# A change to a kernel

A Trainium2 kernel in Tile. Each change is traced through the code before it is run; then its result is given, and at the end why.

## The inputs

From the reference program:

~~~python
D_MODEL = 1024
BATCH = 1
SEQ = 256
DEPTH = 2
BLOCK_Q = 128
DIFF_HEADS = 4
DIFF_QK_DIM = 32
DIFF_V_DIM = 64
FOX_HEADS = 6
FOX_HEAD_DIM = 64
MLA_HEADS = 6
MLA_Q_RANK = 256
MLA_KV_RANK = 128
MLA_NOPE_DIM = 64
MLA_ROPE_DIM = 32
MLA_V_DIM = 64
ROPE_THETA = 10000.0
REL_BUCKETS = 32
REL_MAX_DIST = 128
DIFF_WIDTH = DIFF_HEADS * DIFF_V_DIM
FOX_WIDTH = FOX_HEADS * FOX_HEAD_DIM
MLA_WIDTH = MLA_HEADS * MLA_V_DIM
MIX_WIDTH = DIFF_WIDTH + FOX_WIDTH + MLA_WIDTH
IN_SIZES = (
    DIFF_HEADS * 2 * DIFF_QK_DIM,
    DIFF_HEADS * 2 * DIFF_QK_DIM,
    DIFF_WIDTH,
    FOX_WIDTH,
    FOX_WIDTH,
    FOX_WIDTH,
    FOX_HEADS,
    MLA_Q_RANK,
    MLA_KV_RANK,
    MLA_ROPE_DIM,
)
IN_WIDTH = sum(IN_SIZES)
IN_OFFSETS = tuple(int(o) for o in np.cumsum(IN_SIZES)[:-1])
D_FF_DENSE = 2816
N_EXPERTS = 8
TOP_K = 2
D_FF_EXPERT = 3584
N_DENSE = (DEPTH + 1) // 2
N_MOE = DEPTH // 2
NORM_EPS = 1e-6
kernel_name = "hymba_style_diff_fox_mla_moe_trunk"
~~~

The reference program's inputs, by name, type and shape:

~~~text
x: float32 [1, 256, 1024]
c: float32 [1, 1024]
w_ada: float32 [2, 1024, 6144]
b_ada: float32 [2, 6144]
attn_norm: float32 [2, 1024]
ffn_norm: float32 [2, 1024]
w_in: float32 [2, 1024, 2342]
b_forget: float32 [2, 6]
diff_lambda: float32 [2, 4, 32]
diff_subln: float32 [2, 64]
rel_bias: float32 [32, 4]
mla_q_norm: float32 [2, 256]
mla_kv_norm: float32 [2, 128]
w_uq: float32 [2, 256, 576]
w_ukv: float32 [2, 128, 768]
w_out: float32 [2, 1024, 1024]
ffn_w_gate: float32 [1, 1024, 2816]
ffn_w_up: float32 [1, 1024, 2816]
ffn_w_down: float32 [1, 2816, 1024]
router_w: float32 [1, 1024, 8]
moe_w_gate: float32 [1, 8, 1024, 3584]
moe_w_up: float32 [1, 8, 1024, 3584]
moe_w_down: float32 [1, 8, 3584, 1024]
final_norm: float32 [1024]
~~~

## The kernel

This version passes the check below. Parts that the changes do not touch are left out, as marked.

~~~python
import math
from contextlib import ExitStack, nullcontext
import concourse.bass as bass
import concourse.tile as tile
from concourse import mybir
from concourse._compat import with_exitstack
F32 = mybir.dt.float32
F32R = mybir.dt.float32r
BF = mybir.dt.bfloat16
I32 = mybir.dt.int32
AF = mybir.ActivationFunctionType
OP = mybir.AluOpType
AX = mybir.AxisListType
P = 128
D = 1024
KD = 8
S = 256
DEPTH = 2
EPS = 1e-6
FF = 2816
NE = 8
FE = 3584
NEG = -1e30
C_ID, C_ONE, C_GT, C_LT, C_IOTA, C_JLT, C_COS, C_SIN, C_MASK, C_N = 0, 128, 256, 384, 512, 640, 768, 832, 896, 1024
# ... lines 25 to 30 left out
):
    nc = tc.nc
    pe, act, dve, pool, sync = nc.tensor, nc.scalar, nc.vector, nc.gpsimd, nc.sync
    cpool = ctx.enter_context(tc.tile_pool(name="cpool", bufs=1))
    rawp = ctx.enter_context(tc.tile_pool(name="rawp", bufs=5))
    smp = ctx.enter_context(tc.tile_pool(name="smp", bufs=4))
    gfp = ctx.enter_context(tc.tile_pool(name="gfp", bufs=1))
    wkp = ctx.enter_context(tc.tile_pool(name="wkp", bufs=2))
    bigp = ctx.enter_context(tc.tile_pool(name="bigp", bufs=1))
    dramp = ctx.enter_context(tc.tile_pool(name="dramp", bufs=1, space=bass.MemoryType.DRAM))
    pmm = ctx.enter_context(tc.tile_pool(name="pmm", bufs=2, space=bass.MemoryType.PSUM))
    ptp = ctx.enter_context(tc.tile_pool(name="ptp", bufs=2, space=bass.MemoryType.PSUM))
    st2 = ExitStack()
    pdn = st2.enter_context(tc.tile_pool(name="pdn", bufs=4, space=bass.MemoryType.PSUM))
    st0 = ExitStack()
    whp = st0.enter_context(tc.tile_pool(name="whp", bufs=4, side="right"))
    wlp = st0.enter_context(tc.tile_pool(name="wlp", bufs=4, side="right"))
    modp = st0.enter_context(tc.tile_pool(name="modp", bufs=1, side="right"))
    mixp = st0.enter_context(tc.tile_pool(name="mixp", bufs=1, side="right"))
    st1 = ExitStack()
    accp = st1.enter_context(tc.tile_pool(name="accp", bufs=1, side="right"))
    def mm_bank():
        return pmm.tile([P, 512], F32, tag="mm", name="mm")
    def tp_bank():
        return ptp.tile([P, 512], F32, tag="tp", name="tp")
    def dn_bank():
        return pdn.tile([P, 512], F32, tag="dn", name="dn")
    cst = cpool.tile([P, C_N], F32, name="cst")
    c8 = cpool.tile([KD, P], F32, name="c8")
    sync.dma_start(c8, c.rearrange("b (k p) -> (b k) p", p=P))
    sync.dma_start(cst[:, 0:2 * P], cst_d[:, 0:2 * P])
    X = cpool.tile([P, 2, D], F32, name="X")
    ident = cst[:, C_ID:C_ID + P]
# ... lines 64 to 67 left out
    ahead = cst[:, C_JLT:C_JLT + 128].rearrange("p (t e j) -> p t e j", t=2, e=8)
    cos2 = cst[:, C_COS:C_COS + 64].rearrange("p (t r) -> p t r", t=2)
    sin2 = cst[:, C_SIN:C_SIN + 64].rearrange("p (t r) -> p t r", t=2)
    onesr = cpool.tile([P, P], F32R, name="onesr")
    act.copy(onesr, ones)
    rows_d = dramp.tile([6, D], F32, name="rows_d")
    mhalf = cpool.tile([P, 16], F32, name="mhalf")
    pool.memset(mhalf, -0.5)
    raw_state = {"pools": [rawp], "i": 0}
    def raw_tile():
        if hook.get("small"):
            return rawf.tile([P, 1024], F32, tag="rawf", name="rawf")
        ps = raw_state["pools"]
        t = ps[raw_state["i"] % len(ps)].tile([P, 2048], F32, tag="raw", name="raw")
        raw_state["i"] += 1
        return t
    pre = []
    def load_w(src, a, n, ahead=False):
        if pre and not ahead and not hook.get("small"):
            offset, v = pre.pop(0)
            assert offset == src.offset
            return v
        t = raw_tile()
        v = t[:, :a * n].rearrange("p (a n) -> p a n", a=a)
        sync.dma_start(v, src)
        return v
    hook = {"tick": None, "pool": 192}
    marks = {}
    queue = []
    def after(order, e):
        return tc.issue_after(marks[order[e]]) if e in order else nullcontext()
    def split(raw, a, n):
        hi = whp.tile([P, 1024], F32R, tag="hi", name="hi")
        lo = wlp.tile([P, 1024], F32R, tag="lo", name="lo")
# ... lines 102 to 113 left out
    def halves(raws):
        for k0, src, a, n in raws:
            step = max(1, 1024 // n)
            rv = None if hook.get("small") else load_w(src, a, n)
            for i in range(0, a, step):
                m = min(step, a - i)
                hv, lv = split(load_w(src[:, i:i + m], m, n) if rv is None else rv[:, i:i + m], m, n)
                yield [(k0 + i + j, hv[:, j], lv[:, j]) for j in range(m)]
                if hook["tick"] and i == 0:
                    hook["tick"]()
    def mm3(ps, xh, xl, wh, wl, start, stop):
        pe.matmul(ps, xh, wh, start=start, stop=False)
        pe.matmul(ps, xl, wh, start=False, stop=False)
        pe.matmul(ps, xh, wl, start=False, stop=stop)
    def rsqrt_mean(ss, n, inv):
        v = smp.tile([P, 16], F32, tag="rs_v", name="rs_v")[:, :n]
        y = smp.tile([P, 16], F32, tag="rs_y", name="rs_y")[:, :n]
        pool.tensor_scalar(v, ss, inv, EPS, op0=OP.mult, op1=OP.add)
        pool.tensor_tensor(y, v, mhalf[:, :n], op=OP.pow)
        return y
    def rsqrt_sum(ss):
        v = smp.tile([P, 1], F32, tag="rq_v", name="rq_v")
        y = smp.tile([P, 1], F32, tag="rq_y", name="rq_y")
        pool.tensor_scalar(v, ss[:, 0:1], ss[:, 1:2], 1.0 / D, op0=OP.add, op1=OP.mult)
        marks["pool"] = pool.tensor_tensor(y, v, mhalf[:, :1], op=OP.pow).ins
        return y
    NS = 582
    sm_t = modp.tile([P, DEPTH, NS], F32, name="sm_t")
    lam_t = cpool.tile([P, DEPTH, 4], F32, name="lam_t")
    small = []
    def small_prep():
        sync.dma_start(sm_t.rearrange("p l n -> p (l n)"), small_d.to_broadcast([P, DEPTH * NS]))
        for l in range(DEPTH):
            lam = lam_t[:, l, 2:3]
            gsub = sm_t[:, l, 384:448]
            small.append((sm_t[:, l, 0:256], sm_t[:, l, 256:384], gsub, sm_t[:, l, 448:454], lam))
# ... lines 150 to 166 left out
    c_act = cpool.tile([P, KD], F32, name="c_act")
    dve.tensor_copy(c_act, cps[:, :KD])
    NAMES = ["sh_a", "G_a", "g_a", "sh_f", "G_f", "g_f"]
    mod = {}
    def bc_load(src, n):
        r = raw_tile()[:, :n]
        sync.dma_start(r, src.to_broadcast([P, n]))
        return r
    def row_tile(nm):
        if nm == "g_f":
            return gfp.tile([P, D], F32, tag="g_f", name=nm)
        return modp.tile([P, D], F32, tag=nm if nm[0] == "g" else nm[0], name=nm)
    def gain_row(l, nm):
        return bc_load((attn_norm if nm == "G_a" else ffn_norm)[l:l + 1, :], D)
    def mod_row(l, i, banks, gain=None):
        nm = NAMES[i]
        t = row_tile(nm)
        if nm[0] == "G" and gain is None:
            gain = gain_row(l, nm)
        for h in range(2):
            cs = slice(512 * h, 512 * h + 512)
            if gain is not None:
                dve.scalar_tensor_tensor(t[:, cs], banks[h], 1.0, gain[:, cs], op0=OP.add, op1=OP.mult)
            else:
                act.copy(t[:, cs], banks[h])
        mod[l, nm] = t
    def sum_rows(acc, exact=False):
        banks = []
# ... lines 195 to 205 left out
    def spill_row(l, i, acc, banks):
        gain = None
        if NAMES[i][0] == "G":
            gain = raw_tile()[0:1, :D]
            sync.dma_start(gain, ffn_norm[l:l + 1, :])
        for h in range(2):
            cs = slice(512 * h, 512 * h + 512)
            if gain is not None:
                dve.scalar_tensor_tensor(acc[0:1, cs], banks[h][0:1, :], 1.0, gain[:, cs], op0=OP.add, op1=OP.mult)
            else:
                act.copy(acc[0:1, cs], banks[h][0:1, :])
        act.dma_start(rows_d[i:i + 1, :], acc[0:1, :])
    def fetch_row(l, i):
        t = row_tile(NAMES[i])
        sync.dma_start(t, rows_d[i:i + 1, :].to_broadcast([P, D]))
        mod[l, NAMES[i]] = t
    def ada_acc(l, i):
        acc = accp.tile([P, D], F32, tag="acc", name="acc", bufs=2)
        pool.memset(acc, 0.0)
        sync.dma_start(acc[0:1, :], b_ada[l:l + 1, D * i:D * i + D])
        wv = w_ada[l].rearrange("(k p) n -> p k n", p=P)
        for k in range(0, KD, 2):
            raw = load_w(wv[:, k:k + 2, D * i:D * i + D], 2, D)
            for j in range(2):
                ck = c_act[:, k + j:k + j + 1]
                dve.scalar_tensor_tensor(acc, raw[:, j], ck, acc, op0=OP.mult, op1=OP.add)
            yield acc
    def ada_seq(todo, spill=()):
        wait = []
        def close():
            l0, i0, a0 = wait.pop(0)
            if (l0, i0) in spill:
                spill_row(l0, i0, a0, sum_rows(a0))
            else:
                mod_row(l0, i0, sum_rows(a0, not spill))
        for l, i in todo:
            for n, acc in enumerate(ada_acc(l, i)):
                if n == 1 and wait:
                    close()
                yield
            wait.append((l, i, acc))
        yield
        close()
    def run_all(g):
        r = None
        for r in g:
            pass
        return r
    class Norm:
        def __init__(self, sh, G):
            self.sh, self.G, self.late = sh, G, None
            self.h = [wkp.tile([P, D], F32, tag="h", name="h") for _ in range(2)]
            self.ss = [smp.tile([P, 2], F32, tag="ss", name="ss") for _ in range(2)]
# ... lines 259 to 273 left out
        def prescale(self):
            for t in range(2):
                for h in range(2):
                    cs = slice(512 * h, 512 * h + 512)
                    act.activation(self.h[t][:, cs], X[:, t, cs], AF.Square, accum_out=self.ss[t][:, h:h + 1])
                pool.tensor_scalar(self.ss[t][:, 0:1], self.ss[t][:, 0:1], D * EPS, None, op0=OP.add)
                r = rsqrt_sum(self.ss[t])
                act.activation(self.h[t], X[:, t], AF.Copy, scale=r)
        def finish_half(self, q):
            if q == 0:
                self.T = (bigp.tile([P, KD, S], F32R, tag="xT_hi", name="xT_hi"), bigp.tile([P, KD, S], F32R, tag="xT_lo", name="xT_lo"))
            cs = slice(512 * q, 512 * q + 512)
            pool.tensor_mul(self.h[1][:, cs], self.h[1][:, cs], self.G[:, cs])
            dve.tensor_mul(self.h[0][:, cs], self.h[0][:, cs], self.G[:, cs])
            e = dve.tensor_add(self.h[0][:, cs], self.h[0][:, cs], self.sh[:, cs]).ins
            self.turn(0, q)
            with tc.issue_after(e):
                dve.tensor_add(self.h[1][:, cs], self.h[1][:, cs], self.sh[:, cs])
            self.turn(1, q)
        def turn(self, t, q):
            b = tp_bank().rearrange("p (k n) -> p k n", k=4)
            for k in range(4):
                pe.transpose(b[:, k], self.h[t][:, 512 * q + k * P:512 * q + (k + 1) * P], ident)
            hv, lv = (self.T[i][:, 4 * q:4 * q + 4, t * P:(t + 1) * P] for i in range(2))
            marks["act"] = act.copy(hv, b).ins
            marks["dve"] = dve.tensor_sub(lv, b, hv).ins
        def finish(self, t):
            if t == 0:
                self.T = (bigp.tile([P, KD, S], F32R, tag="xT_hi", name="xT_hi"), bigp.tile([P, KD, S], F32R, tag="xT_lo", name="xT_lo"))
            h = self.h[t]
            if t == 1 and self.late:
                self.late()
            r = rsqrt_sum(self.ss[t])
            for q in range(2):
                cs = slice(512 * q, 512 * q + 512)
                dve.scalar_tensor_tensor(h[:, cs], h[:, cs], r, self.sh[:, cs], op0=OP.mult, op1=OP.add)
                self.turn(t, q)
        def finish_both(self):
            self.T = (bigp.tile([P, KD, S], F32R, tag="xT_hi", name="xT_hi"), bigp.tile([P, KD, S], F32R, tag="xT_lo", name="xT_lo"))
# ... lines 313 to 332 left out
    def gemm_part(banks, hT, raws, n, done, blk=1):
# ... lines 334 to 346 left out
    def gemm_group(hT, raws, n, blk=1):
        banks = [mm_bank() for _ in range(2)]
        gemm_part(banks, hT, raws, n, 0, blk)
        return banks
    def in_cols(l, c0, n):
        win = w_in[l].rearrange("(k p) n -> p k n", p=P)
        return [(4 * i, win[:, 4 * i:4 * i + 4, c0:c0 + n], 4, n) for i in range(2)]
    COLS_E, COLS_A = (1920, 422), (0, 512)
    BM = accp.tile([P, 4, 384], F32, name="BM")
    W = 4 * 384
    scr = dramp.tile([P, W], F32, name="scr")
    def bm_build():
        t = accp.tile([P, D], F32, tag="acc", name="oh", bufs=2)
        oh, rbb = t[0:33, 0:384], t[0:33, 512:1024].rearrange("p (h n) -> p h n", h=4)
        pool.dma_start(oh, oh_d)
        rb = smp.tile([33, 4], F32, name="rb", bufs=1)
        pool.dma_start(rb, rb_d)
        pool.tensor_copy(rbb, rb[:, :, None].to_broadcast([33, 4, P]))
        for h in range(4):
            b = tp_bank()
            pe.matmul(b[:, :384], rbb[:, h], oh, start=True, stop=True)
            act.copy(BM[:, h], b[:, :384])
    def bm_store():
        with tc.issue_after(marks["act"]):
            act.dma_start(scr, BM.rearrange("p h i -> p (h i)"))
    def bm_load():
        src = bass.AP(tensor=scr.tensor, offset=scr.offset + 127, ap=[[W - 1, P], [384, 4], [1, S]])
        sync.dma_start(BM[:, :, 0:S], src)
        pool.tensor_copy(BM[:, :, S:384], BM[:, :, P:S])
    def startup(nrm):
        brow = mixp.tile([1, D], F32, tag="mT_lo", name="brow")
        act.dma_start(brow, b_ada[0:1, 0:D])
        cb = mixp.tile([P, KD, P], F32, tag="mT_hi", name="cb")
        dve.tensor_copy(cb, c_act[:, :, None].to_broadcast([P, KD, P]))
        acc = modp.tile([P, D], F32, tag="ga", name="acc0")
        dve.memset(acc, 0.0)
        act.dma_start(acc[0:1, :], b_ada[0:1, D:2 * D])
        gain = accp.tile([P, D], F32, tag="acc", name="gain", bufs=2)
# ... lines 385 to 421 left out
    def mixer(l, hT, after_fox, after_E=None, begun=None):
        lam_init = 0.8 - 0.6 * math.exp(-0.3 * l)
        mT = (mixp.tile([P, KD, S], F32R, tag="mT_hi", name="mT_hi"), mixp.tile([P, KD, S], F32R, tag="mT_lo", name="mT_lo"))
        with ExitStack() as st:
            ap = st.enter_context(tc.tile_pool(name=f"att{l}", bufs=1, side="right"))
            pp = st.enter_context(tc.tile_pool(name=f"prob{l}", bufs=2, side="right"))
            def wcols(c0, n):
                return in_cols(l, c0, n)
            identb = ap.tile([P, P], BF, name="identb")
            pool.tensor_copy(identb, ident)
            maskb = ap.tile([P, P], BF, name="maskb")
            pool.tensor_copy(maskb, cst[:, C_MASK:C_MASK + P])
            gq, gkv, gsub, bfg, lam = small[l]
            def pair_T(nat, hd, h0):
                o = ap.tile([P, 4, S], F32, tag="qkT", name="qkT", bufs=2)
                for t in range(2):
                    tb = tp_bank().rearrange("p (k n) -> p k n", k=4)
                    for k in range(4):
                        pe.transpose(tb[:hd, k], nat[:, t, 6 * (k // 2) + h0 + k % 2, :], ident)
                    (act.copy if t else dve.tensor_copy)(o[:hd, :, t * P:(t + 1) * P], tb[:hd])
                return o
            def probs(l1, l0, scale, p=None):
                mx = smp.tile([P, 4], F32, tag="mx", name="mx")
# ... lines 445 to 447 left out
                if p is None:
                    p = pp.tile([P, 2, 384], F32, tag="p", name="p")
                rs = smp.tile([P, 4], F32, tag="rs", name="rs")
# ... lines 451 to 453 left out
                ri = smp.tile([P, 4], F32, tag="ri", name="ri")
                dve.reciprocal(ri, rs)
                return p, ri
            def transpose_p(p, eng):
                tb = tp_bank().rearrange("p (k n) -> p k n", k=4)
                for i in range(3):
                    pe.transpose(tb[:, i], p[:, i * P:(i + 1) * P], ident)
                pt = pp.tile([P, 3, P], F32, tag="pt", name="pt", bufs=2)
                (act.copy if eng or l == 0 else dve.tensor_copy)(pt, tb[:, 0:3])
                return pt
# ... lines 464 to 478 left out
            def pair_V(p, v, h0, chunk):
                pts = [transpose_p(p[:, j], j) for j in range(2)]
                ob = dn_bank()
                for j in range(2):
                    o = ob[64 * j:64 * j + 64, 0:256]
                    pe.matmul(o[:, 0:128], v[:, 0, h0 + j], pts[j][:, 2], start=True, stop=True)
                    pe.matmul(o[:, 128:256], v[:, 0, h0 + j], pts[j][:, 0], start=True, stop=False)
                    pe.matmul(o[:, 128:256], v[:, 1, h0 + j], pts[j][:, 1], start=False, stop=True)
                act.copy(mT[0][:, chunk], ob[:, 0:256])
                marks["mla"] = dve.tensor_sub(mT[1][:, chunk], ob[:, 0:256], mT[0][:, chunk]).ins
            def pairs(nat, hd, v, chunk, scale, mid=None):
                ps = []
                for u in range(3):
                    ps.append(pair_S(pair_T(nat, hd, 2 * u), hd, scale))
                    if mid and u == 0:
                        mid()
                    if u:
                        pair_V(ps[u - 1], v(), 2 * (u - 1), chunk + u - 1)
                pair_V(ps[2], v(), 4, chunk + 2)
# ... lines 498 to 510 left out
            qk_m = ap.tile([P, 2 * 13 * 96], F32, tag="nat", name="qk_m").rearrange("p (t h d) -> p t h d", t=2, h=13)
            v_m = ap.tile([P, 2, 6, 64], F32, tag="v", name="v_m")
            cT = ap.tile([P, 1024], F32, tag="dqk", name="cT")[:, :3 * S].rearrange("p (k n) -> p k n", k=3)
            zf = ap.tile([P, 2, 6], F32, name="zf")
            for t in range(2):
                b = bE[t]
                cn = wkp.tile([P, D], F32, tag="h", name="cn")
                ss = smp.tile([P, 2], F32, tag="ss2", name="ss2")
# ... lines 519 to 529 left out
            for t in range(2):
# ... lines 531 to 540 left out
                rt = wkp.tile([P, D], F32, tag="h", name="rt")
# ... lines 542 to 550 left out
            az = ap.tile([P, 2, 6], F32, name="az")
            lf = ap.tile([P, 2, 6], F32, name="lf")
# ... lines 553 to 562 left out
            fG = ap.tile([P, 2, 6], F32, name="fG")
# ... lines 564 to 571 left out
            dqk = ap.tile([P, 1024], F32, tag="dqk", name="dqk").rearrange("p (t n) -> p t n", t=2)
            for t in range(2):
                (act.copy if t or l == 0 else dve.tensor_copy)(dqk[:, t], bA[t])
            dT = ap.tile([P, 4, S], F32, name="dT")
# ... lines 576 to 581 left out
            dv = ap.tile([P, 2, 4, 64], F32, name="dv")
            f_qk = ap.tile([P, 2 * 13 * 96], F32, tag="nat", name="f_qk")[:, :2 * 12 * 65].rearrange("p (t h d) -> p t h d", t=2, h=12)
# ... lines 584 to 589 left out
            def diff_S(h):
                lt = pp.tile([P, 2, 384], F32, tag="p", name="lt")
# ... lines 592 to 599 left out
                rl = smp.tile([P, 4], F32, tag="rl", name="rl")
# ... lines 601 to 607 left out
            def diff_V(p, h):
                pt = transpose_p(p[:, 0], h % 2)
                pe.matmul(dps[:, 0, h], pt[:, 2], dv[:, 0, h], start=True, stop=True)
                pe.matmul(dps[:, 1, h], pt[:, 0], dv[:, 0, h], start=True, stop=False)
                pe.matmul(dps[:, 1, h], pt[:, 1], dv[:, 1, h], start=False, stop=True)
# ... lines 613 to 623 left out
            od = ap.tile([P, 1024], F32, tag="dqk", name="od")[:, :512].rearrange("p (h d) -> p h d", h=8)
            osq = wkp.tile([P, D], F32, tag="h", name="osq")[:, :512].rearrange("p (h d) -> p h d", h=8)
            act.activation(osq, dps, AF.Square)
            dve.tensor_mul(od, dps, gsub[:, None, :].to_broadcast([P, 8, 64]))
            v8 = smp.tile([P, 8], F32, tag="v8", name="v8")
# ... lines 629 to 631 left out
            def diff_T():
                tb = tp_bank().rearrange("p (k n) -> p k n", k=2)
                for t in range(2):
                    for k in range(2):
                        pe.transpose(tb[:, k, t * P:(t + 1) * P], od[:, 4 * t + 2 * k:4 * t + 2 * k + 2, :].rearrange("p h d -> p (h d)"), ident)
                act.copy(mT[0][:, 0:2], tb)
                dve.tensor_sub(mT[1][:, 0:2], tb, mT[0][:, 0:2])
            fv = ap.tile([P, 2, 6, 64], F32, tag="v", name="fv")
            def get_fv():
                if "fv" not in mod:
                    mod["fv"] = 1
                    bD = gemm_group(hT, wcols(1536, 384), 384)
                    for t in range(2):
                        (act.copy if t else dve.tensor_copy)(fv[:, t], bD[t][:, 0:384].rearrange("p (h d) -> p h d", h=6))
                return fv
# ... lines 647 to 650 left out
    def out_proj(l, mT, nrm, between=None):
# ... lines 652 to 682 left out
        if l:
            nrm.finish_both()
    def in_srcs(w, c0, n):
        return [(4 * i, w[:, 4 * i:4 * i + 4, c0:c0 + n], 4, n) for i in range(2)]
    def gate_up(fp, xT, T, wg, wu, c0, n, blk=1, need=None):
        gs, ub = [], []
        for which, w in ((0, wg), (1, wu)):
# ... lines 690 to 704 left out
            for t in range(T):
                if which == 0:
                    a = fp.tile([P, 512], F32, tag=f"a{t}", name="a")
# ... lines 708 to 712 left out
    def down_srcs(wd, r0, n, step=2):
        raws = []
        for j in range(0, n // P, step):
            m = min(step, n // P - j)
            raws.append((j, wd[r0 + j * P:r0 + (j + m) * P, :].rearrange("(k p) n -> p k n", p=P), m, D))
        return raws
    def act_T(fp, gs, T, n):
        J = n // P
        hi = fp.tile([P, 4, T * P], F32R, tag="aT_hi", name="aT_hi")
        lo = fp.tile([P, 4, T * P], F32R, tag="aT_lo", name="aT_lo")
        for t in range(T):
            tb = tp_bank().rearrange("p (k n) -> p k n", k=4)
            for j in range(J):
                pe.transpose(tb[:, j], gs[t][:, j * P:(j + 1) * P], ident)
            act.copy(hi[:, :J, t * P:(t + 1) * P], tb[:, :J])
            dve.tensor_sub(lo[:, :J, t * P:(t + 1) * P], tb[:, :J], hi[:, :J, t * P:(t + 1) * P])
        return hi, lo
    def down(aT, T, raws, banks, J, start, stop):
        blk = 3 if stop and T > 1 else 2 if stop else 1
        hs = halves(raws)
# ... lines 733 to 743 left out
    def swiglu_stream(fp, jobs, on_done, between=None, blk0=1):
        pend = None
        banks = {}
        def finish(p):
            aT, T, raws, n, first, last, key = p
            if first:
                banks[key] = [[dn_bank() for _ in range(2)] for _ in range(T)]
            down(aT, T, raws, banks[key], n // P, first, last)
            if last:
                on_done(key, banks.pop(key))
# ... lines 754 to 764 left out
    def ticker(gen, per):
        acc = [0.0]
        def tick():
            acc[0] += per
            while acc[0] >= 1:
                acc[0] -= 1
                next(gen, None)
        hook["tick"] = tick
        return gen
# ... lines 774 to 783 left out
    with tc.tile_pool(name="ffn", bufs=2, side="right") as fp:
        wg = ffn_w_gate[0].rearrange("(k p) n -> p k n", p=P)
        wu = ffn_w_up[0].rearrange("(k p) n -> p k n", p=P)
        jobs = []
        c0 = 0
        ws = [512] * 4 + [384] * 2
        for i, n in enumerate(ws):
            jobs.append((None, hT, 2, wg, wu, ffn_w_down[0], c0, n, i == 0, i == len(ws) - 1, 0))
            c0 += n
        ada = ticker(ada_seq([(1, 4), (1, 5)] + [(1, 0), (1, 1), (0, 5), (1, 2)], [(1, 4), (1, 5)]), 0.72)
        box = []
        def ffn_done(key, banks):
            hook["tick"] = None
            n = Norm(mod[1, "sh_a"], mod[1, "G_a"])
            for t in range(2):
                for h in range(2):
                    n.part(t, h, banks[t][h], mod[0, "g_f"])
                n.finish(t)
            box.append(n)
        swiglu_stream(fp, jobs, ffn_done, None, blk0=2)
        hT = box[0].T
    before = ada
    ada = ada_seq([(1, 3)])
    def rows_1():
        run_all(ada)
        for i in (4, 5):
            fetch_row(1, i)
# ... lines 811 to 814 left out
    mp = ctx.enter_context(tc.tile_pool(name="moe", bufs=1))
    Hn = (mp.tile([P, 2, D], F32R, name="H_hi"), mp.tile([P, 2, D], F32R, name="H_lo"))
    rw = mp.tile([P, KD, NE], F32, name="rw")
    pool.dma_start(rw, router_w[0].rearrange("(k p) e -> p k e", p=P))
    trib = mp.tile([P, 2, P], BF, name="trib")
    dve.tensor_copy(trib[:, 0], tri_lt)
    dve.tensor_copy(trib[:, 1], ones)
    fold = mp.tile([2 * NE, NE], F32, name="fold")
    dve.tensor_add(fold, ident[:2 * NE, 0:NE], ident[:2 * NE, NE:2 * NE])
    rwr = mp.tile([P, KD, 2 * NE], F32R, name="rwr")
    raw2 = ctx.enter_context(tc.tile_pool(name="raw2", bufs=4, reuse_waits="tile"))
    def split_router():
        with tc.issue_after(marks["sq"]):
            act.copy(rwr[:, :, 0:NE], rw)
        with tc.issue_after(marks["gain"]):
            dve.tensor_sub(rwr[:, :, NE:2 * NE], rw, rwr[:, :, 0:NE])
    out_proj(1, mT, nrm, split_router)
    hT = nrm.T
    st0.close()
    raw3 = ctx.enter_context(tc.tile_pool(name="raw3", bufs=5, reuse_waits="tile"))
    raw_state.update(pools=[raw2] * 4 + [rawp] * 5 + [raw3] * 5, i=0)
    sel = mp.tile([P, 2, NE], BF, name="sel")
    comb = mp.tile([P, 2, NE], F32, name="comb")
    pos = mp.tile([P, 2, NE], F32, name="pos")
    lb = tp_bank()
    for k in range(KD):
        pe.matmul(lb[0:2 * NE, 0:S], rwr[:, k], hT[0][:, k], start=(k == 0), stop=False)
    for k in range(KD):
        pe.matmul(lb[0:NE, 0:S], rwr[:, k, 0:NE], hT[1][:, k], start=False, stop=(k == KD - 1))
    lT = mp.tile([2 * NE, S], F32, name="lT")
    marks["lT"] = act.copy(lT, lb[0:2 * NE, 0:S]).ins
    lb = tp_bank()
    for t in range(2):
        pe.matmul(lb[:, NE * t:NE * t + NE], lT[:, t * P:(t + 1) * P], fold, start=True, stop=True)
    lg = mp.tile([P, 2, NE], F32, name="lg")
    dve.tensor_copy(lg, lb[:, 0:2 * NE].rearrange("p (t e) -> p t e", t=2))
    gt = mp.tile([P, 2, NE, NE], F32, name="gt")
    dve.tensor_sub(gt, lg[:, :, None, :].to_broadcast([P, 2, NE, NE]), lg[:, :, :, None].to_broadcast([P, 2, NE, NE]))
    dve.tensor_tensor(gt, gt, ahead, op=OP.is_ge)
    rank = mp.tile([P, 2, NE], F32, name="rank")
    dve.reduce_sum(rank, gt, axis=AX.X)
    marks["sel"] = dve.tensor_scalar(sel, rank, 1.5, None, op0=OP.is_lt).ins
    pb = tp_bank()
    pe.matmul(pb[:, 0:8], trib[:, 0], sel[:, 0], start=True, stop=True)
    pe.matmul(pb[:, 8:16], trib[:, 1], sel[:, 0], start=True, stop=False)
    pe.matmul(pb[:, 8:16], trib[:, 0], sel[:, 1], start=False, stop=True)
    dve.scalar_tensor_tensor(pos, pb[:, 0:16].rearrange("p (t e) -> p t e", t=2), 1.0, sel, op0=OP.add, op1=OP.mult)
    cnt = mp.tile([P, 1], I32, name="cnt")
    def count():
        cb = tp_bank()
        pe.matmul(cb[:, 0:8], trib[:, 1], sel[:, 0], start=True, stop=False)
        pe.matmul(cb[:, 0:8], trib[:, 1], sel[:, 1], start=False, stop=True)
        cmax = mp.tile([P, 1], F32, name="cmax")
        dve.reduce_max(cmax, cb[:, 0:8], axis=AX.X)
        dve.tensor_copy(cnt, cmax)
    for t in range(2):
        with tc.issue_after(marks["sq"] if t == 0 else marks["act"]):
            marks["H"] = act.copy(Hn[0][:, t], nrm.h[t]).ins
        with tc.issue_after(marks["pool"]):
            pool.tensor_sub(Hn[1][:, t], nrm.h[t], Hn[0][:, t])
    def combine_weights():
        for t in range(2):
            m1 = smp.tile([P, 1], F32, tag="m1", name="m1")
            with tc.issue_after(marks["OHP"]):
                dve.reduce_max(m1, lg[:, t], axis=AX.X)
            pool.tensor_scalar(m1, m1, -1.0, None, op0=OP.mult)
            ex = smp.tile([P, NE], F32, tag="ex", name="ex")
            act.activation(ex, lg[:, t], AF.Exp, bias=m1)
            sm = smp.tile([P, 1], F32, tag="sm", name="sm")
            dve.scalar_tensor_tensor(comb[:, t], ex, 1.0, sel[:, t], op0=OP.mult, op1=OP.mult, accum_out=sm)
            dve.reciprocal(sm, sm)
            dve.tensor_scalar(comb[:, t], comb[:, t], sm, None, op0=OP.mult)
    st2.close()
    pup = ctx.enter_context(tc.tile_pool(name="pup", bufs=2, space=bass.MemoryType.PSUM))
    pyp = ctx.enter_context(tc.tile_pool(name="pyp", bufs=2, space=bass.MemoryType.PSUM))
    fpm = ctx.enter_context(tc.tile_pool(name="fpm", bufs=2))
    rawf = ctx.enter_context(tc.tile_pool(name="rawf", bufs=1))
    fin = rawf.tile([P, D], F32, name="fin")
    sync.dma_start(fin, final_norm.rearrange("(o d) -> o d", o=1).to_broadcast([P, D]))
    gf = mod[1, "g_f"]
    ss_f = mp.tile([P, 2, 2], F32, name="ss_f")
    T3, C = 3, 96
    WS = [1024, 1024, 1024, 512]
    def up_bank():
        return pup.tile([P, 512], F32, tag="up", name="up")
    def dn2_bank():
        return pyp.tile([P, 512], F32, tag="y", name="y")
    def pieces(src, r, n):
        step = (1024 if hook.get("small") else 2048) // n
        for i in range(0, r, step):
            m = min(step, r - i)
            yield i, m, load_w(src[:, i:i + m], m, n)
    def place(banks, t, w):
        return banks[t * w // 512], t * w % 512
    def project(x, n, src, w, banks):
        nw = w // 4
        for k0, m, raw in pieces(src, KD, w):
            for k in range(m):
                for t in range(T3):
                    b, o = place(banks, t, nw)
                    xs = x[:, k0 + k, C * n + 32 * t:C * n + 32 * t + 32]
                    for j in range(4):
                        pe.matmul(b[32 * j:32 * j + 32, o:o + nw], xs, raw[:, k, nw * j:nw * j + nw],
                                  start=(k0 + k == 0 and o == 0), stop=(k0 + k == KD - 1), skip_group_check=True)
    def back(aT, w, src, banks, first, last):
        nw = w // 4
        R = w // P
        for m0, mm_, raw in pieces(src, R, D):
            for i in range(mm_):
                m = m0 + i
                j, cc = m * P // nw, m * P % nw // P
                for t in range(T3):
                    b, o = place(banks, t, 256)
                    for q in range(4):
                        pe.matmul(b[32 * q:32 * q + 32, o:o + 256], aT[:, cc, t, 32 * j:32 * j + 32], raw[:, i, 256 * q:256 * q + 256],
                                  start=(first and m == 0 and o == 0), stop=(last and m == R - 1), skip_group_check=True)
    def groups(w):
        per = 512 // w
        return [(b, b * per, min(per, T3 - b * per)) for b in range((T3 + per - 1) // per)]
    def turn_units(a, w):
        nc_ = w // 4 // P
        aT = fpm.tile([P, 2, T3, P], F32, tag="aT", name="aT")
        flat = aT.rearrange("p c t n -> p (c t n)")
        idx = [(cc, t) for cc in range(nc_) for t in range(T3)]
        for b0 in range(0, len(idx), 4):
            part = idx[b0:b0 + 4]
            tb = tp_bank()
            for i, (cc, t) in enumerate(part):
                pe.transpose(tb[:, i * P:(i + 1) * P], a[:, t, cc * P:(cc + 1) * P], ident)
            (dve.tensor_copy if b0 else act.copy)(flat[:, b0 * P:(b0 + len(part)) * P], tb[:, :len(part) * P])
        return aT
    def moe_pass(base, fin=None):
        posb = pos
        if base:
            posb = smp.tile([P, 2, NE], F32, tag="posb", name="posb", bufs=1)
            dve.tensor_scalar(posb, pos, float(-base), None, op0=OP.add)
        hot = {}
        def one_hot(pr):
            if pr % 2 == 0:
                hot[pr // 2] = fpm.tile([P, 2, 4, C], F32R, tag="OHP", name="OHP", bufs=1)
            OHP = hot[pr // 2]
            for t in range(2):
                marks["OHP"] = dve.tensor_tensor(OHP[:, t, pr % 2 * 2:pr % 2 * 2 + 2], iota[:, None, 0:C].to_broadcast([P, 2, C]),
                                                 posb[:, t, 2 * pr:2 * pr + 2, None].to_broadcast([P, 2, C]), op=OP.is_equal).ins
        def gather(pr):
            xg = bigp.tile([P, KD, S], F32, tag=("xT_hi", "xT_lo")[pr % 2], name="xg")[:, :, 0:2 * C]
            for k in range(0, KD, 2):
                b = tp_bank()[:, 0:4 * C].rearrange("p (k n) -> p k n", k=2)
                for kk in range(2):
                    for i in range(2):
                        for t in range(2):
                            pe.matmul(b[:, kk], Hn[i][:, t, (k + kk) * P:(k + kk + 1) * P], hot[pr // 2][:, t, pr % 2 * 2:pr % 2 * 2 + 2],
                                      start=(i == 0 and t == 0), stop=(i == 1 and t == 1))
                (act.copy if k % 4 else dve.tensor_copy)(xg[:, k:k + 2], b)
            return xg
        def scatter(e, banks):
            final = fin is not None and e == NE - 1
            Y = wkp.tile([P, D], F32, tag="h", name="Y")
            for t in range(T3):
                b, o = place(banks, t, 256)
                for q in range(4):
                    cq = slice(256 * q, 256 * q + 256)
                    dve.tensor_mul(Y[32 * t:32 * t + 32, cq], b[32 * q:32 * q + 32, o:o + 256], gf[32 * q:32 * q + 32, cq])
            tb = tp_bank()
            for t in range(2):
                pe.transpose(tb[0:C, t * P:(t + 1) * P], hot[e // 4][:, t, e % 4].bitcast(F32), ident)
            pt = fpm.tile([P, S], F32R, tag="ptm", name="ptm", bufs=1)
            act.copy(pt[0:C], tb[0:C, 0:S])
            yh = fpm.tile([P, D], F32R, tag="yh", name="yh", bufs=1)
            yl = fpm.tile([P, D], F32R, tag="yl", name="yl", bufs=1)
            for h in range(2):
                cs = slice(512 * h, 512 * h + 512)
                act.copy(yh[0:C, cs], Y[0:C, cs])
                dve.tensor_sub(yl[0:C, cs], Y[0:C, cs], yh[0:C, cs])
            for t in range(2):
                for h in range(2):
                    cs = slice(512 * h, 512 * h + 512)
                    b = (up_bank if final and t else tp_bank)()
                    pe.matmul(b, pt[0:C, t * P:(t + 1) * P], yh[0:C, cs], start=True, stop=False)
                    pe.matmul(b, pt[0:C, t * P:(t + 1) * P], yl[0:C, cs], start=False, stop=True)
                    dve.scalar_tensor_tensor(X[:, t, cs], b, comb[:, t, e:e + 1], X[:, t, cs], op0=OP.mult, op1=OP.add)
                    if final:
                        act.activation(b, X[:, t, cs], AF.Square, accum_out=ss_f[:, t, h:h + 1])
                        if h == 0:
                            pool.tensor_scalar(ss_f[:, t, 0:1], ss_f[:, t, 0:1], D * EPS, None, op0=OP.add)
                if final:
                    r = rsqrt_sum(ss_f[:, t])
                    o = wkp.tile([P, D], F32, tag="h", name="o")
                    for q in range(2):
                        cq = slice(512 * q, 512 * q + 512)
                        dve.scalar_tensor_tensor(o[:, cq], X[:, t, cq], r, fin[:, cq], op0=OP.mult, op1=OP.mult)
                        sync.dma_start(out[0, t * P:(t + 1) * P, cq], o[:, cq])
        nxt = None
        pend = None
        ybanks = None
        def finish(p):
            nonlocal ybanks
            e, aT, w, src, first, last = p
            if first:
                ybanks = [dn2_bank() for _ in range(2)]
            back(aT, w, src, ybanks, first, last)
            if last:
                scatter(e, ybanks)
        for e in range(NE):
            if e % 4 == 0:
                one_hot(e // 2)
                xg = gather(e // 2)
            elif e % 2 == 0:
                xg = nxt
            wg = moe_w_gate[0, e].rearrange("(k p) n -> p k n", p=P)
            wu = moe_w_up[0, e].rearrange("(k p) n -> p k n", p=P)
            c0 = 0
            for s_, w in enumerate(WS):
                nw = w // 4
                gs = groups(nw)
                gb = [mm_bank() for _ in gs]
                project(xg, e % 2, wg[:, :, c0:c0 + w], w, gb)
                a = fpm.tile([P, T3, 256], F32, tag="a", name="a")
                for b, t0, n in gs:
                    act.activation(a[:, t0:t0 + n, 0:nw], gb[b][:, 0:n * nw].rearrange("p (t n) -> p t n", t=n), AF.Silu)
                ub = [up_bank() for _ in gs]
                project(xg, e % 2, wu[:, :, c0:c0 + w], w, ub)
                for b, t0, n in gs:
                    av = a[:, t0:t0 + n, 0:nw]
                    dve.tensor_mul(av, av, ub[b][:, 0:n * nw].rearrange("p (t n) -> p t n", t=n))
                src = moe_w_down[0, e, c0:c0 + w].rearrange("(m p) n -> p m n", p=P)
                if pend:
                    finish(pend)
                pend = (e, turn_units(a, w), w, src, s_ == 0, s_ == len(WS) - 1)
                if base == 0 and e == 0 and s_ == 0:
                    count()
                    combine_weights()
                if s_ == 1 and e % 4 == 0:
                    one_hot(e // 2 + 1)
                if s_ == 1 and e % 4 == 1:
                    nxt = gather(e // 2 + 1)
                c0 += w
            if e % 4 == 3:
                finish(pend)
                pend = None
                yield
    def load_ahead(e):
        c0 = 0
        for w in WS[:1]:
            for wt in (moe_w_gate, moe_w_up):
                src, r = wt[0, e].rearrange("(k p) n -> p k n", p=P)[:, :, c0:c0 + w], 2048 // w
                for i in range(0, KD, r):
                    v = src[:, i:i + r]
                    pre.append((v.offset, load_w(v, r, w, ahead=True)))
            c0 += w
    main = moe_pass(0, fin)
    next(main)
    load_ahead(4)
    rv = nc.values_load(cnt[0:1, 0:1], min_val=0, max_val=S)
    with tc.If(rv > C):
        hook["small"] = True
        for b in (C, 2 * C):
            for _ in moe_pass(b):
                pass
        hook["small"] = False
    for _ in main:
        pass
_INS = ["x", "c", "w_ada", "b_ada", "attn_norm", "ffn_norm", "w_in", "w_uq", "w_ukv", "w_out", "ffn_w_gate",
        "ffn_w_up", "ffn_w_down", "router_w", "moe_w_gate", "moe_w_up", "moe_w_down", "final_norm"]
_PACKED = ["b_forget", "diff_lambda", "diff_subln", "rel_bias", "mla_q_norm", "mla_kv_norm"]
_OUTS = [((1, S, D), "float32")]
def _constants():
# ... lines 1082 to 1091 left out
    cst[:, C_JLT:C_JLT + 128] = np.tile(np.where(e[None, :] < e[:, None], f(0), np.finfo(f).tiny).reshape(1, 64), (1, 2))
# ... lines 1093 to 1109 left out
def _layout(inputs):
    import numpy as np
    g = {n: np.asarray(inputs[n]) for n in _PACKED}
    rows = [np.concatenate([g["mla_q_norm"][l], g["mla_kv_norm"][l], g["diff_subln"][l], g["b_forget"][l],
                            g["diff_lambda"][l].reshape(-1)]) for l in range(DEPTH)]
    small = np.ascontiguousarray(np.concatenate(rows)[None, :])
    rb = np.concatenate([g["rel_bias"], np.ones((1, 4), np.float32)], 0)
    return small, rb
def kernel(**inputs):
# ... lines 1119 to 1129 left out
    for name, a in vals:
        arrays[f"in_{name}_dram"] = a
        args.append(nc.dram_tensor(f"in_{name}_dram", a.shape, _mybir.dt.from_np(a.dtype), kind="ExternalInput").ap())
    for i, (shape, dtype) in enumerate(_OUTS):
        dt = _mybir.dt.from_np(_np.dtype(dtype))
        args.append(nc.dram_tensor(f"out_{i}_dram", shape, dt, kind="ExternalOutput").ap())
# ... lines 1136 to 1140 left out
~~~

## The check

Each version is built for the chip and then run in the instruction-level simulator with its race detector on. The run must end, and the outputs must be finite and agree with the reference within bounds. A version can fail by a data race, a semaphore race, a deadlock, NaN or inf, wrong values, a read of memory that it has not written, or a refusal by the build. The simulator fills memory that was never written with NaN and refuses most reads of bytes that still belong to an earlier tile. Tile gives a tile its slot at its first write; tiles of one tag take their slots in the order in which the code first writes them, while other ready work may be reordered; a deadlock over slots is found when the kernel is built. The race detector takes semaphore waits and drains, with what follows from them, as order. Queue order serves between TensorE's matmuls and transposes, except in the row-tile case below; on another engine it does not order a compute instruction's write after an earlier compute instruction's read, whatever the distance. It also counts as data races, when nothing orders them, two engines on one PSUM bank and 32-partition quadrant, reads included; two matmuls from different row tiles of one tiling mode into one bank and quadrant; and two Pool instructions in which different Q7 cores both read or both write the same 16 partitions, the cores being counted from each operand's start partition. A wait on an engine's compute instruction covers its earlier compute instructions. Most reads of SBUF or PSUM bytes last written under another tensor's name are refused, padding included.

## Change 1, to the kernel above

~~~diff
--- before.py
+++ after.py
@@ -833,6 +833,10 @@
     st0.close()
     raw3 = ctx.enter_context(tc.tile_pool(name="raw3", bufs=5, reuse_waits="tile"))
     raw_state.update(pools=[raw2] * 4 + [rawp] * 5 + [raw3] * 5, i=0)
+    for wt, c0, n in ((moe_w_gate, 0, 4), (moe_w_up, 0, 4), (moe_w_gate, 1024, 4), (moe_w_up, 1024, 2)):
+        for k in range(0, 2 * n, 2):
+            v = wt[0, 0].rearrange("(k p) n -> p k n", p=P)[:, k:k + 2, c0:c0 + 1024]
+            pre.append((v.offset, load_w(v, 2, 1024, ahead=True)))
     sel = mp.tile([P, 2, NE], BF, name="sel")
     comb = mp.tile([P, 2, NE], F32, name="comb")
     pos = mp.tile([P, 2, NE], F32, name="pos")
@@ -867,6 +871,7 @@
         cmax = mp.tile([P, 1], F32, name="cmax")
         dve.reduce_max(cmax, cb[:, 0:8], axis=AX.X)
         dve.tensor_copy(cnt, cmax)
+    count()
     for t in range(2):
         with tc.issue_after(marks["sq"] if t == 0 else marks["act"]):
             marks["H"] = act.copy(Hn[0][:, t], nrm.h[t]).ins
@@ -875,8 +880,7 @@
     def combine_weights():
         for t in range(2):
             m1 = smp.tile([P, 1], F32, tag="m1", name="m1")
-            with tc.issue_after(marks["OHP"]):
-                dve.reduce_max(m1, lg[:, t], axis=AX.X)
+            dve.reduce_max(m1, lg[:, t], axis=AX.X)
             pool.tensor_scalar(m1, m1, -1.0, None, op0=OP.mult)
             ex = smp.tile([P, NE], F32, tag="ex", name="ex")
             act.activation(ex, lg[:, t], AF.Exp, bias=m1)
@@ -933,7 +937,7 @@
         return [(b, b * per, min(per, T3 - b * per)) for b in range((T3 + per - 1) // per)]
     def turn_units(a, w):
         nc_ = w // 4 // P
-        aT = fpm.tile([P, 2, T3, P], F32, tag="aT", name="aT")
+        aT = fpm.tile([P, 2, T3, P], F32, tag="aT", name="aT", bufs=1)
         flat = aT.rearrange("p c t n -> p (c t n)")
         idx = [(cc, t) for cc in range(nc_) for t in range(T3)]
         for b0 in range(0, len(idx), 4):
@@ -943,7 +947,7 @@
                 pe.transpose(tb[:, i * P:(i + 1) * P], a[:, t, cc * P:(cc + 1) * P], ident)
             (dve.tensor_copy if b0 else act.copy)(flat[:, b0 * P:(b0 + len(part)) * P], tb[:, :len(part) * P])
         return aT
-    def moe_pass(base, fin=None):
+    def moe_pass(base, fin=None, first=None):
         posb = pos
         if base:
             posb = smp.tile([P, 2, NE], F32, tag="posb", name="posb", bufs=1)
@@ -951,13 +955,13 @@
         hot = {}
         def one_hot(pr):
             if pr % 2 == 0:
-                hot[pr // 2] = fpm.tile([P, 2, 4, C], F32R, tag="OHP", name="OHP", bufs=1)
+                hot[pr // 2] = fpm.tile([P, 2, 4, C], F32R, tag="OHB" if base else "OHP", name="OHP", bufs=1 if base else 2)
             OHP = hot[pr // 2]
             for t in range(2):
                 marks["OHP"] = dve.tensor_tensor(OHP[:, t, pr % 2 * 2:pr % 2 * 2 + 2], iota[:, None, 0:C].to_broadcast([P, 2, C]),
                                                  posb[:, t, 2 * pr:2 * pr + 2, None].to_broadcast([P, 2, C]), op=OP.is_equal).ins
         def gather(pr):
-            xg = bigp.tile([P, KD, S], F32, tag=("xT_hi", "xT_lo")[pr % 2], name="xg")[:, :, 0:2 * C]
+            xg = bigp.tile([P, KD, S], F32, tag=("xT_hi", "xT_lo")[1 if base else pr % 2], name="xg")[:, :, 0:2 * C]
             for k in range(0, KD, 2):
                 b = tp_bank()[:, 0:4 * C].rearrange("p (k n) -> p k n", k=2)
                 for kk in range(2):
@@ -967,25 +971,33 @@
                                       start=(i == 0 and t == 0), stop=(i == 1 and t == 1))
                 (act.copy if k % 4 else dve.tensor_copy)(xg[:, k:k + 2], b)
             return xg
-        def scatter(e, banks):
-            final = fin is not None and e == NE - 1
+        def take(banks):
             Y = wkp.tile([P, D], F32, tag="h", name="Y")
             for t in range(T3):
                 b, o = place(banks, t, 256)
-                for q in range(4):
+                for q in range(2):
                     cq = slice(256 * q, 256 * q + 256)
                     dve.tensor_mul(Y[32 * t:32 * t + 32, cq], b[32 * q:32 * q + 32, o:o + 256], gf[32 * q:32 * q + 32, cq])
-            tb = tp_bank()
-            for t in range(2):
-                pe.transpose(tb[0:C, t * P:(t + 1) * P], hot[e // 4][:, t, e % 4].bitcast(F32), ident)
-            pt = fpm.tile([P, S], F32R, tag="ptm", name="ptm", bufs=1)
-            act.copy(pt[0:C], tb[0:C, 0:S])
+                for q in range(2, 4):
+                    cq = slice(256 * q, 256 * q + 256)
+                    act.copy(Y[32 * t:32 * t + 32, cq], b[32 * q:32 * q + 32, o:o + 256])
+            dve.tensor_mul(Y[0:C, 512:1024], Y[0:C, 512:1024], gf[0:C, 512:1024])
             yh = fpm.tile([P, D], F32R, tag="yh", name="yh", bufs=1)
             yl = fpm.tile([P, D], F32R, tag="yl", name="yl", bufs=1)
             for h in range(2):
                 cs = slice(512 * h, 512 * h + 512)
                 act.copy(yh[0:C, cs], Y[0:C, cs])
                 dve.tensor_sub(yl[0:C, cs], Y[0:C, cs], yh[0:C, cs])
+            return yh, yl
+        def turn_hot(e):
+            tb = tp_bank()
+            for t in range(2):
+                pe.transpose(tb[0:C, t * P:(t + 1) * P], hot[e // 4][:, t, e % 4].bitcast(F32), ident)
+            pt = fpm.tile([P, S], F32R, tag="ptm", name="ptm", bufs=1)
+            act.copy(pt[0:C], tb[0:C, 0:S])
+            return pt
+        def scatter(e, pt, yh, yl):
+            final = fin is not None and e == NE - 1
             for t in range(2):
                 for h in range(2):
                     cs = slice(512 * h, 512 * h + 512)
@@ -1007,6 +1019,7 @@
         nxt = None
         pend = None
         ybanks = None
+        late = []
         def finish(p):
             nonlocal ybanks
             e, aT, w, src, first, last = p
@@ -1014,11 +1027,19 @@
                 ybanks = [dn2_bank() for _ in range(2)]
             back(aT, w, src, ybanks, first, last)
             if last:
-                scatter(e, ybanks)
+                late.append((e, turn_hot(e), *take(ybanks)))
         for e in range(NE):
-            if e % 4 == 0:
-                one_hot(e // 2)
-                xg = gather(e // 2)
+            if e == 0:
+                one_hot(0)
+                xg = gather(0)
+                if base == 0:
+                    yield
+            elif base and e == 4:
+                finish(pend)
+                pend = None
+                scatter(*late.pop())
+                one_hot(2)
+                xg = gather(2)
             elif e % 2 == 0:
                 xg = nxt
             wg = moe_w_gate[0, e].rearrange("(k p) n -> p k n", p=P)
@@ -1029,9 +1050,11 @@
                 gs = groups(nw)
                 gb = [mm_bank() for _ in gs]
                 project(xg, e % 2, wg[:, :, c0:c0 + w], w, gb)
-                a = fpm.tile([P, T3, 256], F32, tag="a", name="a")
+                a = fpm.tile([P, T3, 256], F32, tag="a", name="a", bufs=1)
                 for b, t0, n in gs:
                     act.activation(a[:, t0:t0 + n, 0:nw], gb[b][:, 0:n * nw].rearrange("p (t n) -> p t n", t=n), AF.Silu)
+                if late:
+                    scatter(*late.pop())
                 ub = [up_bank() for _ in gs]
                 project(xg, e % 2, wu[:, :, c0:c0 + w], w, ub)
                 for b, t0, n in gs:
@@ -1042,32 +1065,22 @@
                     finish(pend)
                 pend = (e, turn_units(a, w), w, src, s_ == 0, s_ == len(WS) - 1)
                 if base == 0 and e == 0 and s_ == 0:
-                    count()
                     combine_weights()
                 if s_ == 1 and e % 4 == 0:
                     one_hot(e // 2 + 1)
-                if s_ == 1 and e % 4 == 1:
+                if s_ == 2 and e == 3 and not base:
+                    one_hot(2)
+                if s_ == 2 and e % 2 and e < NE - 1 and not (base and e == 3):
                     nxt = gather(e // 2 + 1)
                 c0 += w
-            if e % 4 == 3:
-                finish(pend)
-                pend = None
-                yield
-    def load_ahead(e):
-        c0 = 0
-        for w in WS[:1]:
-            for wt in (moe_w_gate, moe_w_up):
-                src, r = wt[0, e].rearrange("(k p) n -> p k n", p=P)[:, :, c0:c0 + w], 2048 // w
-                for i in range(0, KD, r):
-                    v = src[:, i:i + r]
-                    pre.append((v.offset, load_w(v, r, w, ahead=True)))
-            c0 += w
+        finish(pend)
+        scatter(*late.pop())
     main = moe_pass(0, fin)
     next(main)
-    load_ahead(4)
     rv = nc.values_load(cnt[0:1, 0:1], min_val=0, max_val=S)
     with tc.If(rv > C):
         hook["small"] = True
+        combine_weights()
         for b in (C, 2 * C):
             for _ in moe_pass(b):
                 pass
~~~

### Trace

1. Hunks in order.
 - Fourteen raw tiles are loaded early into `pre` (pools `raw2`, `rawp`, `raw3`).
 - `count()` moves before the `Hn` copies.
 - `combine_weights` loses `issue_after(marks["OHP"])`.
 - `aT` gets bufs=1.
 - `moe_pass` gains an unused `first`.
 - One-hot tag becomes `OHP` with bufs=2, or `OHB` with bufs=1 for overflow passes.
 - `gather` uses tag `xT_lo` for every overflow pair.
 - `scatter` is split into `take`, `turn_hot` and `scatter`; half of the PSUM reads go to ScalarE.
 - `late` defers the scatter to the next step.
 - The loop yields after `gather(0)`; `base and e == 4` drains first.
 - `a` gets bufs=1; the scatter runs between gate and up.
 - `one_hot` and `gather` calls move; `load_ahead` goes; `combine_weights()` is also called inside the If.

2. The prefetch list. Gate 0 gives k = 0, 2, 4, 6; up 0 the same; gate 1024 the same; up 1024 has n=2, so k = 0, 2. That is 4+4+4+2 = 14, equal to the 4+5+5 slots in `raw_state`. In the main pass, `pieces` has step 2048//1024 = 2, and expert 0 consumes gate s0, up s0, then gate s1, up s1, with no `back` load between them (`pend` is None at s0, and at s1 `finish` follows up). The fourteen pops match `assert offset == src.offset`. The third piece of up s1 finds `pre` empty and reloads slot 0, whose reader was gate s0.

3. Does the If disturb `pre`? `if pre and not ahead and not hook.get("small")` skips popping while small is set, and loads there go to `rawf`. The fourteen tiles therefore stay live across the If. `rawf` exists before the generator is created. Closed.

4. The early DMAs write into space freed by `st0.close()`. `raw3` is opened in the same place as before, after `out_proj`. The only sync DMA printed after them before the experts is `fin`, which depends on none of the held slots.

5. `count()` reads `sel` and `trib`, both already written; `cnt` is written once, by `dve.tensor_copy(cnt, cmax)`, before `values_load`. Nothing else writes `cnt` later, since the call in the loop was removed.

6. Is `comb` written before use? An overflow scatter reads `comb[:, t, e:e+1]`; the If calls `combine_weights()` first. The main pass calls it at e=0, s_=0, and the first main scatter is at e=1, s_=1. The second write repeats the same values from `lg` and `sel`. The removed `issue_after` was an ordering edge on one engine, not a data wait; `lg` is covered by its own dependency.

7. Space in `fpm`, per partition. `OHP` is 2·4·96·4 = 3072 bytes; a second slot and `OHB` add 6144. `aT` is 2·3·128·4 = 3072 and `a` is 3·256·4 = 3072; one slot less each removes 6144. The net is zero.

8. Single `aT`. `finish(pend)` traces `back`, the last reader of the old `aT`, before `turn_units` writes the new one. Single `a`: the Silu of step s+1 comes after the transposes of step s. The base e=4 drain sets `pend = None` after its `back`. No circular wait in either.

9. `late`, by hand. e=0 s3 is pending; at e=1 s0 `finish` appends (0, pt, yh, yl); at e=1 s1 `scatter` pops it. Expert 7's predecessor is popped at e=7 s1; the tail runs `finish(pend)` and then the last scatter. In an overflow pass expert 3 is finished and scattered at the top of e=4. `yh`, `yl` and `ptm` have one slot each, and every pop precedes the next `take`. `ybanks` for expert e+1 are taken at s1 in `finish`, after `take` traced its reads at s0.

10. One-hots. Main: `one_hot(0)`, pair 1 at e=0 s1, pair 2 at e=3 s2 in a second `OHP` slot, pair 3 at e=4 s1. `turn_hot(3)` runs at e=4 s0 and reads `hot[0]`, still in its own slot. Overflow: the one `OHB` slot is rewritten at e=4 after `turn_hot(3)`. Gathers at e=1, 3, 5 find their pairs built; at base e=3 the gather is skipped and done at e=4.

11. Suspicion: in an overflow pass `gather(1)` runs at e=1, s_=2 into `xT_lo`, while the current `xg` is also `xT_lo` (one slot) and is still read by s_=3. Can this lock? The new tile's first write waits for the old tile's release, which needs the s3 projections. Those need `mm`, `up`, `rawf` and `a`, not `tp`.

12. Continuing: the gather may fill two `tp` banks and then hold. The next users of `tp` are its own later banks and `turn_units` of s3, which is traced after both projections. Since ready work may be reordered past the held copies, the s3 projections proceed, the old `xg` is released, and the copies follow. e=5 with pair 3 is the same. The main `xg` sits in `xT_hi`, untouched. No cycle, provided the projections are scheduled past the held copies.

13. Main gathers: pair 1 into `xT_lo`, pair 2 into `xT_hi` at e=3 (last read at e=1), pair 3 into `xT_lo` at e=5 (last read at e=3). Slots are free in time.

14. `take`: DVE reads quadrants 0 and 1, ScalarE quadrants 2 and 3 of a bank. The Trainium skill's PSUM page says different quadrants of one bank may be accessed together, and Tile serializes the same-bank accesses of two engines within one tile anyway. ScalarE may read PSUM in fp32. Input at partition 32q with output at 32t shifts quadrants, as the passing DVE line did; the Trainium skill does not state a limit for ScalarE.

15. Values in `take`: columns 512:1024 are copied, then multiplied by `gf[0:C, 512:1024]`. `gf` was fetched with `to_broadcast([P, D])`, so its rows are equal and the product is unchanged. All of `Y[0:96]` is written before `yh` and `yl` read it; both SBUF inputs start at partition 0.

16. Omitted lines of `out_proj` and `part` touch none of the new names as far as the printed lines show.

17. Forecast: no fault was found. The riskiest new access is the overflow `gather` into the `xT_lo` slot still in use; it closes because the s3 projections need no `tp` bank and the new tile's first write waits for release. The version should pass.

Verdict before the run: it passes the check (chance of passing: 77 in 100).

### Result

The version passed the check. It also gave the right result on a Trainium2 chip.

## Why change 1 passed

A near version deadlocked:

~~~text
DeadlockException: Deadlock detected!
Tile posb_16046 (needed by I-16047, InstTensorScalarPtr from kernel.py::954) is waiting for a slot of tag 'posb' (without tag= or offset=, a tile's tag is its name) of pool 'smp' (bufs=1); all of that tag's slots are held by posb_4782.
Tile OHP_9987 (needed by I-9988, InstTensorTensor from kernel.py::961) is waiting for a slot of tag 'OHB' of pool 'fpm' (bufs=1); all of that tag's slots are held by OHP_4784.
Tile rawf_10378 (needed by I-10379, InstDMACopy from kernel.py::92) is waiting for a slot of tag 'rawf' (without tag= or offset=, a tile's tag is its name) of pool 'rawf' (bufs=1); all of that tag's slots are held by rawf_10364.
[cut]
~~~

From that version to this one:

~~~diff
--- before.py
+++ after.py
@@ -1035,4 +1035,10 @@
                 if base == 0:
                     yield
+            elif base and e == 4:
+                finish(pend)
+                pend = None
+                scatter(*late.pop())
+                one_hot(2)
+                xg = gather(2)
             elif e % 2 == 0:
                 xg = nxt
@@ -1063,7 +1069,7 @@
                 if s_ == 1 and e % 4 == 0:
                     one_hot(e // 2 + 1)
-                if s_ == 2 and e % 4 == 3 and e < NE - 1:
-                    one_hot(e // 2 + 1)
-                if s_ == 2 and e % 2 and e < NE - 1:
+                if s_ == 2 and e == 3 and not base:
+                    one_hot(2)
+                if s_ == 2 and e % 2 and e < NE - 1 and not (base and e == 3):
                     nxt = gather(e // 2 + 1)
                 c0 += w
~~~

The version could most easily have broken at the overflow passes' one-hot tile. Tag `OHB` has one slot (`bufs=1 if base else 2`), and `turn_hot(3)` still reads `hot[0]` when expert 3 finishes.

The near version called `one_hot(e // 2 + 1)` at `s_ == 2 and e % 4 == 3`, so pair 2's new tile was first written at e=3. The last reader of the old tile, `turn_hot(3)`, stands later, in `finish(pend)` at e=4. The message shows this wait: `OHP_9987` waits for tag `OHB`, held by `OHP_4784`. The printed part of the message does not name the link that closes the cycle. It is likely the `tp` banks: `gather(2)` needs `hot[1]`, and its banks are first written before `turn_hot(3)`'s bank, as the check's rule on the order of first writes requires. The `posb` and `rawf` waits are likely consequences.

Here `and not base` and `not (base and e == 3)` keep both calls out of e=3 in overflow passes. The branch `elif base and e == 4:` runs `finish(pend)` and `scatter(*late.pop())` before `one_hot(2)` and `gather(2)`, so every read of the old tile precedes the new first write. The main pass keeps e=3, with two `OHP` slots.

The trace in hindsight. The forecast was right. Step 10 decided it: "the one `OHB` slot is rewritten at e=4 after `turn_hot(3)`". It states this in a clause without following what an earlier rewrite would do, and step 17 calls the `xT_lo` gather riskiest, while the near run broke at `OHB`.

Step 4 is false where it says "The early DMAs write into space freed by `st0.close()`". `raw2` and `rawp` were opened before that call; only the five `raw3` tiles of the fourteen can lie there.

The pass settles the proviso of step 12, that the s3 projections get past the held copies. It also settles the cross-quadrant ScalarE copies that step 14 left open; the chip run gave the right result too. Step 16 rests on left-out lines.

To carry over. When a one-slot tile is rebuilt earlier to prefetch, check whether every deferred reader of the old tile stands before the new first write and, if one does not, whether work between them takes slots that reader needs.
